# A change to a kernel

A Trainium2 kernel in Tile. Each change is traced through the code before it is run; then its result is given, and at the end why.

## The inputs

From the reference program:

~~~python
D_MODEL = 2048
BATCH = 1
SEQ = 256
DEPTH = 2
N_MIXERS = 2
N_FOX = (DEPTH + 1) // 2
N_SWA = DEPTH // 2
Q_BLOCK = 128
FOX_HEADS = 16
FOX_HEAD_DIM = D_MODEL // FOX_HEADS
FOX_WIDTH = FOX_HEADS * FOX_HEAD_DIM
SWA_HEAD_DIM = 64
SWA_Q_HEADS = D_MODEL // SWA_HEAD_DIM
SWA_KV_HEADS = SWA_Q_HEADS // 8
SWA_GROUP = SWA_Q_HEADS // SWA_KV_HEADS
SWA_WINDOW = 128
ROPE_THETA = 500000.0
ROPE_DIM = SWA_HEAD_DIM // 4
D_FF = 5632
CONV_WIDTH = 3
DEEPNORM_ALPHA = (2.0 * DEPTH) ** 0.25
DEEPNORM_BETA = (8.0 * DEPTH) ** -0.25
LN_EPS = 1e-5
ADA_SCALE = 0.2
MAX_POS_OFFSET = 4096
kernel_name = "hybrid_fox_swa_sink_convffn_deepnorm_adaln"
_drawn_inputs = setup_inputs
def setup_inputs(seed: int = 0) -> dict:
    key = jax.random.key(seed)
    ks = jax.random.split(key, 20)
    f32 = jnp.float32
    n = lambda k, shape, s: (jax.random.normal(k, shape, f32) * s)
    D = D_MODEL
    x = n(ks[0], (BATCH, SEQ, D), 1.0)
    c = n(ks[1], (BATCH, D), 1.0)
    offset = jax.random.randint(ks[2], (BATCH, 1), 0, MAX_POS_OFFSET, dtype=jnp.int32)
    positions = (offset + jnp.arange(SEQ, dtype=jnp.int32)[None, :]).astype(jnp.int32)
    fox_w_in = n(ks[3], (N_FOX, D, 3 * FOX_WIDTH + FOX_HEADS), D ** -0.5)
    fox_b_f = n(ks[4], (N_FOX, FOX_HEADS), 0.1)
    fox_w_o = n(ks[5], (N_FOX, FOX_WIDTH, D), FOX_WIDTH ** -0.5 * DEEPNORM_BETA)
    swa_w_in = n(ks[6], (N_SWA, D, (SWA_Q_HEADS + 2 * SWA_KV_HEADS) * SWA_HEAD_DIM), D ** -0.5)
    swa_sinks = n(ks[7], (N_SWA, SWA_Q_HEADS), 0.5)
    swa_w_o = n(ks[8], (N_SWA, SWA_Q_HEADS * SWA_HEAD_DIM, D), (SWA_Q_HEADS * SWA_HEAD_DIM) ** -0.5 * DEEPNORM_BETA)
    ada_w = n(ks[9], (DEPTH, D, 6 * D), ADA_SCALE * D ** -0.5)
    ada_b = n(ks[10], (DEPTH, 6 * D), 0.02)
    ffn_w_up = n(ks[11], (DEPTH, D, 2 * D_FF), D ** -0.5)
    ffn_conv_w = n(ks[12], (DEPTH, CONV_WIDTH, 2 * D_FF), CONV_WIDTH ** -0.5)
    ffn_conv_b = n(ks[13], (DEPTH, 2 * D_FF), 0.02)
    ffn_w_down = n(ks[14], (DEPTH, D_FF, D), D_FF ** -0.5 * DEEPNORM_BETA)
    ln_mix_g = 1.0 + n(ks[15], (DEPTH, D), 0.02)
    ln_mix_b = n(ks[16], (DEPTH, D), 0.02)
    ln_ffn_g = 1.0 + n(ks[17], (DEPTH, D), 0.02)
    ln_ffn_b = n(ks[18], (DEPTH, D), 0.02)
    return {"x": x, "c": c, "positions": positions,
            "fox_w_in": fox_w_in, "fox_b_f": fox_b_f, "fox_w_o": fox_w_o,
            "swa_w_in": swa_w_in, "swa_sinks": swa_sinks, "swa_w_o": swa_w_o,
            "ada_w": ada_w, "ada_b": ada_b,
            "ffn_w_up": ffn_w_up, "ffn_conv_w": ffn_conv_w, "ffn_conv_b": ffn_conv_b, "ffn_w_down": ffn_w_down,
            "ln_mix_g": ln_mix_g, "ln_mix_b": ln_mix_b, "ln_ffn_g": ln_ffn_g, "ln_ffn_b": ln_ffn_b}
def setup_inputs(seed=0):
    import zlib
    import numpy as np
    out = dict(_drawn_inputs(seed))
    spreads = {}
    factors = {'fox_b_f': 6.275, 'swa_sinks': 8.0, 'ada_b': 2.834, 'ffn_conv_b': 6.378}
    for name, (base, spread) in spreads.items():
        noise = np.random.default_rng([zlib.crc32(name.encode()), seed]).standard_normal(out[name].shape)
        drawn = base * np.exp(spread * noise) if base else spread * noise
        out[name] = __import__('jax').numpy.asarray(drawn.astype(out[name].dtype))
    for name, factor in factors.items():
        out[name] = (out[name] * factor).astype(out[name].dtype)
    return out
~~~

## The kernel

This version passes the check below. Parts that the changes do not touch are left out, as marked.

~~~python
import math
from contextlib import ExitStack
import numpy as np
import concourse.bass as bass
import concourse.tile as tile
from concourse import mybir
from concourse._compat import with_exitstack
F32 = mybir.dt.float32
F32R = mybir.dt.float32r
I32 = mybir.dt.int32
AF = mybir.ActivationFunctionType
ALU = mybir.AluOpType
AX = mybir.AxisListType
P = 128
D = 2048
S = 256
NT = S // P
KC = D // P
DEPTH = 2
# ... lines 20 to 22 left out
SKV = 4
SG = SQ // SKV
DH2 = 64
DFF = 5632
CW = 3
ALPHA = (2.0 * DEPTH) ** 0.25
EPS = 1e-5
ROPE_DIM = 16
ROPE_THETA = 500000.0
NEG = -1.0e30
WB = 512
UK = 4
# ... lines 35 to 50 stand in the diff
        return tp.tile([P, 2 * S], F32, tag="t", name=name)
    def bank(name="sm"):
        return psp.tile([P, 512], F32, tag="ps", name=name)
    def w_banks():
        return [bank("ws").rearrange("p (a s) -> p a s", a=2) for _ in range(2)]
    def x_banks():
# ... lines 57 to 62 stand in the diff
    def split_v(h, l, src):
        nc.vector.tensor_copy(h, src)
        nc.vector.tensor_tensor(l, src, f32(h), op=ALU.subtract)
    rows0 = ttile("rows0").rearrange("p (a b) -> p a b", b=P)
    NADA = 6 * KC
    nc.sync.dma_start(rows0[:KC, 0, :], a["c"].rearrange("b (r p) -> (b r) p", p=P))
    adab = a["ada_b"].rearrange("l (r p) -> l r p", p=P)
    nc.sync.dma_start(rows0[:NADA, 1, :], adab[0])
    ident = cst.tile([P, P], F32, name="ident")
    nc.gpsimd.memset(ident, 0.0)
    nc.gpsimd.affine_select(out=ident, in_=ident, compare_op=ALU.not_equal, fill=1.0, base=0,
                            pattern=[[-1, P]], channel_multiplier=1)
    identr = cst.tile([P, P], F32R, name="identr")
    nc.vector.tensor_copy(identr, ident)
    ones = cst.tile([P, P], F32, name="ones")
    nc.gpsimd.memset(ones, 1.0)
    m0 = ttile("m0").rearrange("p (a b) -> p a b", b=P)[:, 0:2, :]
# ... lines 80 to 84 left out
    mask = cst.tile([P, 2, P], F32R, name="mask")
    nc.vector.tensor_copy(mask, m0)
    sel = cst.tile([P, 2, FH], F32, name="sel")
# ... lines 88 to 92 left out
    x = cst.tile([P, NT, D], F32, name="x")
    csil = cst.tile([KC, P], F32, name="csil")
    nc.scalar.activation(csil, rows0[:KC, 0, :], AF.Silu)
    cact = cst.tile([P, KC], F32, name="cact")
    pt = bank()
    nc.tensor.transpose(pt[:, :KC], csil, ident[:KC, :KC])
# ... lines 99 to 111 left out
    def columns():
# ... lines 113 to 115 left out
        for q, nm in enumerate(("ln_mix_g", "ln_mix_b", "ln_ffn_g", "ln_ffn_b")):
# ... lines 117 to 127 left out
        for l in range(DEPTH):
# ... lines 129 to 134 left out
            for j in range(CW + 1):
                nc.tensor.transpose(pt[:, j * NF:(j + 1) * NF], r[:NF, j, :], ident[:NF, :NF])
            yield
            nc.vector.tensor_copy(ccol[:, l].rearrange("p a b -> p (a b)"), pt[:, :(CW + 1) * NF])
    def rotary():
        nc.sync.dma_start(sink, a["swa_sinks"][0].partition_broadcast(P))
        posr = cst.tile([NT, P], I32, name="posr")
        nc.sync.dma_start(posr, a["positions"].rearrange("b (t p) -> (b t) p", p=P))
        yield
        nc.vector.tensor_scalar_mul(nsink, sink, -1.0)
        posf = cst.tile([NT, P], F32, name="posf")
        nc.vector.tensor_copy(posf, posr)
        yield
        pt = bank()
        nc.tensor.transpose(pt[:, :NT], posf, ident[:NT, :NT])
        yield
        posc = cst.tile([P, NT], F32, name="posc")
        nc.vector.tensor_copy(posc, pt[:, :NT])
        inv = [float(np.float32(ROPE_THETA ** (-2.0 * i / ROPE_DIM))) for i in range(HR)]
        ang = cst.tile([P, NT, HR], F32, name="ang")
        for i in range(HR):
            nc.vector.tensor_scalar_mul(ang[:, :, i], posc, inv[i])
        nturn = cst.tile([P, NT, HR], F32, name="nturn")
        nint = cst.tile([P, NT, HR], I32, name="nint")
# ... lines 159 to 163 left out
        c3 = 2 * math.pi - c1 - c2
        for cc in (c1, c2, c3):
            nc.vector.scalar_tensor_tensor(ang, nturn, -cc, ang, op0=ALU.mult, op1=ALU.add)
        PI = float(np.nextafter(np.float32(math.pi), np.float32(0)))
        nc.vector.tensor_scalar(ang, ang, PI, -PI, op0=ALU.min, op1=ALU.max)
        nc.vector.scalar_tensor_tensor(nturn, ang, -1.0, ang, op0=ALU.mult, op1=ALU.max)
        nc.vector.tensor_scalar(nturn, nturn, -1.0, 0.5 * math.pi, op0=ALU.mult, op1=ALU.add)
# ... lines 171 to 177 stand in the diff
        for g in list(post):
            if next(g, post) is post:
                post.remove(g)
    def flush():
        while post:
            run_post()
# ... lines 184 to 205 stand in the diff
                xh, xl = stat(kc + i, t)
                mm(ps[t], xh, h[:, i, :], start=kc + i == 0)
                mm(ps[t], xh, l[:, i, :])
                mm(ps[t], xl, h[:, i, :], stop=kc + i == last)
    def w_mm(ps, kc, h, l, last=KC - 1):
        for i in range(2):
            for f in range(4):
                o = ps[f // 2][:, f % 2, :]
                wh, wl = h[:, i, f * P:(f + 1) * P], l[:, i, f * P:(f + 1) * P]
                mm(o, wh, hH[:, kc + i, :], start=kc + i == 0 and f % 2 == 0, skip_group_check=True)
                mm(o, wh, hL[:, kc + i, :], skip_group_check=True)
                mm(o, wl, hH[:, kc + i, :], stop=kc + i == last, skip_group_check=True)
    def x_stationary(wsrc, col, k0, nk, stat):
        ps = x_banks()
        stream(wsrc, k0, col, list(range(nk)), lambda kc, h, l: x_mm(ps, kc, h, l, stat, nk - 1))
        return ps
    def w_stationary(wsrc, col):
        ps = w_banks()
        stream(wsrc, 0, col, list(range(KC)), lambda kc, h, l: w_mm(ps, kc, h, l))
# ... lines 225 to 228 left out
    def step():
# ... lines 230 to 234 left out
        if bg["wait"] and bg["n"] >= bg["at"]:
            g = bg["wait"].pop(0)
            bg["at"] = bg["n"] + bg["gap"]
            if next(g, bg) is not bg:
                bg["run"].append([g, 0])
    def drain():
        while bg["wait"] or bg["run"]:
            step()
    def tick():
        ada_tick()
        if not feeds:
            step()
    cols = {}
    gates = {}
    ada_list = [(0, 2), (0, 3), (0, 4), (0, 5), (1, 0), (1, 1), (1, 3), (1, 2), (1, 4), (1, 5)]
    ada = {"gen": None, "debt": 0.0, "rate": 0.0, "gate_free": True}
    def ada_vector(l, v):
        acc = cst.tile([P, D], F32, tag="acc", name="acc")
        if v % 3 == 2:
# ... lines 254 to 266 stand in the diff
            ada["gate_free"] = False
            g = cst.tile([P, D], F32, tag="gate", name="gate")
            for j in range(D // 512):
                ps = bank()
                mm(ps, ones, acc[:, j * 512:(j + 1) * 512], start=True, stop=True)
                yield
                nc.scalar.activation(g[:, j * 512:(j + 1) * 512], ps, AF.Copy, bias=1.0)
            gates[l, v] = g
        else:
            ps = bank()
            for k in range(KC):
                mm(ps[:, k:k + 1], acc[:, k * P:(k + 1) * P], ones[:, 0:1], start=True, stop=True)
            yield
            cv = cst.tile([P, KC], F32, tag=f"cv{v}", name="cv")
            nc.vector.scalar_tensor_tensor(cv, ps[:, :KC], 1.0 if v % 3 else 0.0,
                                           acol[:, l, v * KC:(v + 1) * KC], op0=ALU.add, op1=ALU.add)
            cols[l, v] = cv
    def ada_step():
        if ada["gen"] is None:
            if not ada_list:
                return
            ada["gen"] = ada_vector(*ada_list.pop(0))
        if next(ada["gen"], ada) is ada:
            ada["gen"] = None
    def ada_tick():
        ada["debt"] += ada["rate"]
        while ada["debt"] >= 1.0:
            ada["debt"] -= 1.0
            ada_step()
    def ada_need(l, v):
        while (l, v) not in cols and (l, v) not in gates:
            ada_step()
    hH = cst.tile([P, KC, S], F32R, name="hH")
    hL = cst.tile([P, KC, S], F32R, name="hL")
    def mod_turn(k):
# ... lines 302 to 309 stand in the diff
        nc.scalar.activation(tmp[:, :S], ps[:, :S], AF.Identity, bias=B[:, k:k + 1], scale=G[:, k:k + 1])
        nc.vector.tensor_scalar(tmp[:, S:], ps[:, S:], G[:, k + 1:k + 2], B[:, k + 1:k + 2],
                                op0=ALU.mult, op1=ALU.add)
        split(hH[:, k:k + 2, :], hL[:, k:k + 2, :], tmp.rearrange("p (j s) -> p j s", j=2))
    def hstat(kc, t):
        return hH[:, kc, t * P:(t + 1) * P], hL[:, kc, t * P:(t + 1) * P]
    def modulate(G, B, norm):
        def feed(k):
            if k % 4 == 0:
                norm(k // 4)
            mod_pair(G, B, k, mod_turn(k))
        feeds.extend([lambda k=k: feed(k) for k in range(0, KC, 2)])
        for _ in range(2):
            feeds.pop(0)()
    def opening(halves, proj):
        CB = 2 * P
# ... lines 326 to 343 stand in the diff
                        nc.vector.scalar_tensor_tensor(acc[:, v, k % 2, :], w[:, k, :], cact[:, kc:kc + 1],
                                                       acc[:, v, k % 2, :], op0=ALU.mult, op1=ALU.add)
        accs = cst.tile([P, D], F32, tag="acc", name="oacc").rearrange("p (c v q f) -> p c v q f", c=2, v=2, q=2)
        for cb in range(D // CB + 1):
            k = 2 * cb
            if cb < D // CB:
                acc = accs[:, cb % 2]
                ps = bank("cps")
                sums(cb, 0, acc, ps)
                if cb % 2 == 0:
                    c = slice(cb * CB, (cb + 2) * CB)
                    nc.sync.dma_start(x[:, :, c], a["x"][0][:, c].rearrange("(t p) d -> p t d", p=P))
                sums(cb, 1, acc, ps)
                for c in range(4):
                    for q in range(2):
                        mm(ps[:, c:c + 1], acc[:, c // 2, q, c % 2 * P:(c % 2 + 1) * P], ones[:, 0:1],
                           stop=q == 1, skip_group_check=True)
                tps = mod_turn(k)
            hs = halves(k - 2) if cb > 0 else None
            if cb < D // CB:
                for v in range(2):
                    nc.vector.scalar_tensor_tensor(cols[0, v][:, k:k + 2], ps[:, 2 * v:2 * v + 2], float(v),
                                                   acol[:, 0, v * KC + k:v * KC + k + 2], op0=ALU.add, op1=ALU.add)
                mod_pair(cols[0, 1], cols[0, 0], k, tps)
            if cb > 0:
                proj(k - 2, hs)
    stats = cst.tile([P, NT, D // 512, nc.vector.BN_STATS_DIM], F32, name="stats")
    mhalf = cst.tile([P, 1], F32, name="mhalf")
    nc.gpsimd.memset(mhalf, -0.5)
    def residual(ps, d, gate, last):
        for t in range(NT):
            tmp = ttile()
            nc.vector.tensor_tensor(tmp, ps[t], gate[:, d * 512:(d + 1) * 512], op=ALU.mult)
            xs = x[:, t, d * 512:(d + 1) * 512]
            nc.vector.tensor_tensor(xs, xs, tmp, op=ALU.add)
            if last:
                nc.vector.bn_stats(stats[:, t, d, :], xs)
            yield
    def moments():
        mvs = []
        for t in range(NT):
            mv = sp.tile([P, 2], F32, tag="mv", name="mv")
            nc.vector.bn_aggr(mv, stats[:, t].rearrange("p a b -> p (a b)"))
            rs = sp.tile([P, 1], F32, tag="rs", name="rs")
            nc.gpsimd.tensor_scalar_add(rs, mv[:, 1:2], EPS)
            nc.gpsimd.tensor_tensor(rs, rs, mhalf, op=ALU.pow)
            mvs.append((mv, rs))
        return mvs
    def normaliser():
        mvs = moments()
        def chunk(d):
            for t in range(NT):
                xs = x[:, t, d * 512:(d + 1) * 512]
# ... lines 397 to 406 stand in the diff
        yield
# ... lines 408 to 415 stand in the diff
            nc.scalar.mul(x[:, :, d * 512:(d + 1) * 512], x[:, :, d * 512:(d + 1) * 512], ALPHA)
            yield
    def merged(l, v, lng, lnb, ll):
        sh, sc = cols[l, v], cols[l, v + 1]
        G = sp.tile([P, KC], F32, tag="G", name="G")
        B = sp.tile([P, KC], F32, tag="B", name="B")
        nc.vector.tensor_tensor(G, sc, lcol[:, lng, ll, :], op=ALU.mult)
        nc.vector.tensor_tensor(B, sc, lcol[:, lnb, ll, :], op=ALU.mult)
        nc.vector.tensor_tensor(B, B, sh, op=ALU.add)
        return G, B
    def probs(S_ps, skc=None, nskc=None):
        regs = ((0, P), (P, 3 * P))
        nm = sp.tile([P, 2], F32, tag="nm", name="nm")
        for r, (b, e) in enumerate(regs):
# ... lines 430 to 436 stand in the diff
                                 accum_out=ss[:, r:r + 1])
        if skc is not None:
            es = sp.tile([P, 2], F32, tag="es", name="es")
            nc.scalar.activation(es, nm, AF.Exp, bias=skc)
# ... lines 441 to 447 stand in the diff
        scores(sps)
        yield
        pr = probs(sps, *sinks)
# ... lines 451 to 457 stand in the diff
        yield
        ops = bank("o")
        for b, (d0, s0, s1) in enumerate(((0, 0, 2 * P), (P, 2 * P, 3 * P))):
            mm(ops[:, d0:S], v(b), pT[:, s0:s1], start=b == 0, stop=b == 1, skip_group_check=True)
        yield
        rr, oh, ol = o_halves()
        split(oh, ol, ops[rr, :S])
    def o_tile(kc):
        if kc >= KC - 4:
            return hH[:, kc, :], hL[:, kc, :]
        g = gtile("oT")
        return g[:, 0, :], g[:, 1, :]
    def out_proj(oT, full, w_o, l):
        def stat(kc, t):
            while kc not in full:
# ... lines 473 to 498 stand in the diff
            nc.sync.dma_start(bfc[32 * b:32 * b + FH, :], a["fox_b_f"][j:j + 1].rearrange("l h -> h l"))
        wf = wp.tile([P, KC, FH], F32, tag="w", name="wf")
        nc.sync.dma_start(wf, w_in[:, 3 * FW:3 * FW + FH].rearrange("(k p) f -> p k f", p=P))
        fh, fl = ([gtile(n).rearrange("p a b -> p (a b)").rearrange("p (k f) -> p k f", f=P) for _ in range(4)]
                  for n in ("fh", "fl"))
        for q in range(4):
            nc.gpsimd.memset(f32(fh[q]), 0.0)
            nc.gpsimd.memset(f32(fl[q]), 0.0)
            src = wf[:, q * 4:(q + 1) * 4, :]
            for b in range(4):
                bs = slice(32 * b, 32 * b + FH)
                split_v(fh[q][:, :, bs], fl[q][:, :, bs], src)
        def forget():
            lg = bank("lg")
            for kc in range(KC):
                wh, wl = fh[kc // 4][:, kc % 4, :], fl[kc // 4][:, kc % 4, :]
                mm(lg[:, :S], wh, hH[:, kc, :], start=kc == 0)
                mm(lg[:, :S], wh, hL[:, kc, :])
                mm(lg[:, :S], wl, hH[:, kc, :], stop=kc == KC - 1)
            yield
            ze, cc = ttile("ze"), ttile("cc")
            z, e, cum = ze[:, :S], ze[:, S:], cc[:, :S]
            nc.vector.tensor_scalar_add(z, lg[:, :S], bfc)
            nc.vector.scalar_tensor_tensor(e, z, -1.0, z, op0=ALU.mult, op1=ALU.max)
            nc.scalar.activation(e, e, AF.Exp, scale=-1.0)
            nc.scalar.activation(e, e, AF.Ln, bias=1.0)
            yield
            nc.vector.scalar_tensor_tensor(z, z, 0.0, e, op0=ALU.min, op1=ALU.subtract)
            nc.gpsimd.memset(e, 1.0)
            nc.vector.tensor_tensor_scan(cum, e, z, 0.0, op0=ALU.mult, op1=ALU.add)
            cH = gtile("cH")[:, 0, :]
            nc.vector.tensor_copy(cH, cum)
            nc.vector.tensor_tensor(z, cum, f32(cH), op=ALU.subtract)
            nc.gpsimd.memset(A0, 0.0)
            nc.gpsimd.memset(f32(Bm), 1.0)
            nc.vector.tensor_copy(A0[64:64 + FH, :], f32(cH)[64:64 + FH, :])
            nc.vector.tensor_copy(A0[96:96 + FH, :], z[96:96 + FH, :])
            nc.vector.tensor_scalar_mul(Bm[0:FH, :], f32(cH)[0:FH, :], -1.0)
            nc.vector.tensor_scalar_mul(Bm[32:32 + FH, :], z[32:32 + FH, :], -1.0)
            ready.append(True)
        ready = []
        oT, full = {}, set()
        def evac_v(ps, V, then=None):
            for t in range(NT):
                v = f32(gtile("v")).rearrange("p a b -> p (a b)")
                nc.scalar.copy(v, ps[t])
                V.append(v)
                yield
            if then is not None:
                later(then)
        def evac_qk(ps, part, qk):
# ... lines 550 to 558 stand in the diff
                yield
        def head(blk, hh, q, k, V):
            h = blk * 4 + hh
# ... lines 562 to 568 stand in the diff
            def scores(sps):
                for r in range(2):
                    o = sps[:, r * P:(r + 1) * P + r * P]
                    qs = slice(r * P, (r + 1) * P)
                    ks = slice(0, (r + 1) * P)
                    mm(o, A[:, qs], Bm[:, ks], start=True, skip_group_check=True)
                    mm(o, qh[:, qs], kh[:, ks], skip_group_check=True)
                    mm(o, qh[:, qs], kl[:, ks], skip_group_check=True)
                    mm(o, ql[:, qs], kh[:, ks], skip_group_check=True)
                    mm(sps[:, 2 * r * P:(2 * r + 1) * P], identr, mask[:, 1, :], stop=True,
                       skip_group_check=True)
            def o_halves():
                oT[h] = o_tile(h)
                full.add(h)
                return slice(0, P), oT[h][0], oT[h][1]
            hs = slice(hh * P, (hh + 1) * P)
            yield from attend(scores, o_halves, lambda b: V[b][:, hs])
# ... lines 586 to 593 stand in the diff
        def first_block(k, hs):
            w_mm(pq, k, *hs[0])
            w_mm(pk, k, *hs[1])
# ... lines 597 to 614 stand in the diff
        a1, a2 = buf[:, :, 0:HR], buf[:, :, HR:2 * HR]
        cs = cost[:, t:t + 1, :].broadcast_to([P, nh, HR])
        sn = sint[:, t:t + 1, :].broadcast_to([P, nh, HR])
        nc.vector.tensor_tensor(t1, a1, sn, op=ALU.mult)
        nc.vector.tensor_tensor(t2, a2, sn, op=ALU.mult)
        nc.vector.tensor_tensor(t3, a1, cs, op=ALU.mult)
        nc.vector.tensor_tensor(a2, a2, cs, op=ALU.mult)
        nc.vector.tensor_tensor(a1, t3, t2, op=ALU.subtract)
        nc.vector.tensor_tensor(a2, a2, t1, op=ALU.add)
    def swa(l, j):
        w_in, w_o = a["swa_w_in"][j], a["swa_w_o"][j]
        KOFF = SQ * DH2
        kT = [[gtile("kT") for _ in range(SKV // 2)] for _ in range(2)]
        V = [f32(gtile("V")).rearrange("p a (h u d) -> p (a h) u d", h=2, u=2) for _ in range(NT)]
        oT, full = {}, set()
        def evac_kv(t, ps):
            kv = ttile("kv")
            nc.scalar.copy(kv, ps)
            kk = kv[:, 0:SKV * DH2].rearrange("p (h d) -> p h d", d=DH2)
            vv = kv[:, SKV * DH2:].rearrange("p (h d) -> p h d", d=DH2)
            rope(t, kk, SKV)
            kd = ttile("kd")
            kdv = kd.rearrange("p (h u d) -> p h u d", u=2, d=DH2)
            for dup in range(2):
                nc.scalar.copy(kdv[:, :, dup, :], kk)
            yield
            for dup in range(2):
# ... lines 642 to 648 stand in the diff
                split(kT[0][b][:, :, t * P:(t + 1) * P], kT[1][b][:, :, t * P:(t + 1) * P],
                      kpv[:, 2 * b:2 * b + 2, :])
        def evac_q(g, ps):
            qs_, qT = [], []
            for t in range(NT):
                qb = ttile("qb")
                nc.scalar.mul(qb, ps[t], DH2 ** -0.5)
                rope(t, qb.rearrange("p (h d) -> p h d", d=DH2), SG)
                qs_.append(qb)
            yield
            qps = []
            for pp in range(2):
                qp = bank("qp")
# ... lines 662 to 669 stand in the diff
                th, tl = gtile("qh"), gtile("ql")
                split(th, tl, qps[pp].rearrange("p (j s) -> p j s", j=2))
                qT.append((th, tl))
            later([head(g, e, qT) for e in range(SG)])
        def head(g, e, qT):
            h = g * SG + e
            pr = e // 2
            qh, ql = (q[:, pr % 2, :] for q in qT[pr // 2])
            rr = slice((e % 2) * DH2, (e % 2 + 1) * DH2)
            kh, kl = (kT[i][g // 2][rr, g % 2, :] for i in range(2))
            def scores(sps):
                for r in range(2):
                    o = sps[:, r * P:(r + 1) * P + r * P]
                    qs = slice(r * P, (r + 1) * P)
                    ks = slice(0, (r + 1) * P)
                    mk = mask[:, 1, :] if r == 0 else mask.rearrange("p a b -> p (a b)")
                    mm(o, identr, mk, start=True, skip_group_check=True)
                    mm(o, qh[rr, qs], kh[:, ks], skip_group_check=True)
                    mm(o, qh[rr, qs], kl[:, ks], skip_group_check=True)
                    mm(o, ql[rr, qs], kh[:, ks], stop=True, skip_group_check=True)
            def o_halves():
                kc = h // 2
                if e % 2 == 0:
                    oT[kc] = o_tile(kc)
                else:
                    full.add(kc)
                return rr, oT[kc][0][rr, :], oT[kc][1][rr, :]
            vd = lambda v: v[:, g].rearrange("p u d -> p (u d)")
            yield from attend(scores, o_halves, lambda b: vd(V[b]),
# ... lines 699 to 708 stand in the diff
        NB = DFF // WB
        cw = lambda j, f: ccol[:, l, j, f:f + 1]
        def conv(pf, f):
            u = tp.tile([P, S], F32, tag="u", bufs=3, name="u")
            nc.scalar.activation(u, pf, AF.Identity, bias=cw(CW, f), scale=cw(2, f))
            nc.vector.scalar_tensor_tensor(u[:, 1:], pf[:, :S - 1], cw(1, f), u[:, 1:],
                                           op0=ALU.mult, op1=ALU.add)
            nc.vector.scalar_tensor_tensor(u[:, 2:], pf[:, :S - 2], cw(0, f), u[:, 2:],
                                           op0=ALU.mult, op1=ALU.add)
            return u
        def evac(ps, f0, then):
            u = None
            for f in range(5):
                v = conv(ps[f // 2][:, f % 2, :], f0 + f) if f < 4 else None
                if u is not None:
# ... lines 724 to 729 stand in the diff
            return f_
        def gated(sil, gT):
            def f_(f, u):
                nc.vector.tensor_tensor(u, u, sil[f // 2][:, (f % 2) * S:(f % 2 + 1) * S], op=ALU.mult)
                g = gtile("gT")
# ... lines 735 to 759 stand in the diff
        if l > 0:
            ada_need(l, 0)
# ... lines 762 to 768 stand in the diff
        ada_need(l, 3)
# ... lines 770 to 776 stand in the diff
    ov = out[0].rearrange("(t p) d -> p t d", p=P)
    for d in range(D // 512):
# ... lines 779 to 787 stand in the diff
        "ln_mix_g", "ln_mix_b", "ln_ffn_g", "ln_ffn_b"]
def kernel(**inputs):
    import numpy as _np
    import concourse.bacc as _bacc
    import concourse.tile as _tile
    from concourse import mybir as _mybir
    from concourse.bass_utils import run_bass_kernel_spmd as _run
# ... lines 795 to 801 left out
    out = nc.dram_tensor("out_0_dram", (1, S, D), F32, kind="ExternalOutput").ap()
# ... lines 803 to 806 left out
~~~

## The check

Each version is built for the chip and then run in the instruction-level simulator with its race detector on. The run must end, and the outputs must be finite and agree with the reference within bounds. A version can fail by a data race, a semaphore race, a deadlock, NaN or inf, wrong values, a read of memory that it has not written, or a refusal by the build. The simulator fills memory that was never written with NaN and refuses most reads of bytes that still belong to an earlier tile. Tile gives a tile its slot at its first write; tiles of one tag take their slots in the order in which the code first writes them, while other ready work may be reordered; a deadlock over slots is found when the kernel is built. The race detector takes semaphore waits and drains, with what follows from them, as order. Queue order serves between TensorE's matmuls and transposes, except in the row-tile case below; on another engine it does not order a compute instruction's write after an earlier compute instruction's read, whatever the distance. It also counts as data races, when nothing orders them, two engines on one PSUM bank and 32-partition quadrant, reads included; two matmuls from different row tiles of one tiling mode into one bank and quadrant; and two Pool instructions in which different Q7 cores both read or both write the same 16 partitions, the cores being counted from each operand's start partition. A wait on an engine's compute instruction covers its earlier compute instructions. Most reads of SBUF or PSUM bytes last written under another tensor's name are refused, padding included.

## Change 1, to the kernel above

~~~diff
--- before.py
+++ after.py
@@ -35,16 +35,18 @@
 @with_exitstack
 def hybrid_trunk(ctx: ExitStack, tc: tile.TileContext, a: dict, out: bass.AP):
     nc = tc.nc
+    if []:
+        ctx.enter_context(tc.manual_schedule(engines={getattr(mybir.EngineType, e) for e in []}))
     f32 = lambda t: t.bitcast(F32)
     cst = ctx.enter_context(tc.tile_pool(name="cst", bufs=1))
-    wp = ctx.enter_context(tc.tile_pool(name="wp", bufs=5))
+    wp = ctx.enter_context(tc.tile_pool(name="wp", bufs=10))
     hl = ctx.enter_context(tc.tile_pool(name="hl", bufs=4))
-    gp = ctx.enter_context(tc.tile_pool(name="gp", bufs=21))
+    gp = ctx.enter_context(tc.tile_pool(name="gp", bufs=24))
     tp = ctx.enter_context(tc.tile_pool(name="tp", bufs=4))
     sp = ctx.enter_context(tc.tile_pool(name="sp", bufs=4))
     psp = ctx.enter_context(tc.tile_pool(name="psp", bufs=8, space=bass.MemoryType.PSUM))
     def wtile(name="w"):
-        return wp.tile([P, UK, WB], F32, tag="w", name=name)
+        return wp.tile([P, 2, WB], F32, tag="w", name=name)
     def gtile(name="g"):
         return gp.tile([P, 2, S], F32R, tag="g", name=name)
     def ttile(name="t"):
@@ -57,6 +59,11 @@
         return [bank("xs") for _ in range(NT)]
     def mm(o, lhsT, rhs, start=False, stop=False, **kw):
         nc.tensor.matmul(o, lhsT, rhs, start=start, stop=stop, **kw)
+    def pin(ins, on=True):
+        if on:
+            tc.keep_in_program_order(ins)
+    def turn(o, src):
+        nc.tensor.transpose(o.bitcast(F32R), src.bitcast(F32R), identr)
     def split(h, l, src):
         nc.scalar.copy(h, src)
         nc.vector.tensor_tensor(l, src, f32(h), op=ALU.subtract)
@@ -171,7 +178,15 @@
         yield
         nc.scalar.activation(sint, ang, AF.Sin)
         nc.scalar.activation(cost, nturn, AF.Sin)
-    feeds, post = [], []
+    feeds, post, work = [], [], []
+    def then(fn):
+        work.append(fn)
+        if len(work) == 1 and not ahead[0]:
+            settle()
+    ahead = [0]
+    def settle(left=0):
+        while work and (ahead[0] > left or not left):
+            work.pop(0)()
     def defer(gen):
         post.append(gen)
     def run_post():
@@ -184,22 +199,25 @@
     def halve(w2):
         h = hl.tile([P, 2, WB], F32R, tag="wh", name="wh")
         l = hl.tile([P, 2, WB], F32R, tag="wl", name="wl")
-        split(h, l, w2)
+        pin(nc.scalar.copy(h, w2), False)
+        pin(nc.vector.tensor_tensor(l, w2, f32(h), op=ALU.subtract), False)
         return h, l
     def stream(wsrc, row0, col, ks, use):
-        for u in range(0, len(ks), UK):
-            kk = ks[u:u + UK]
-            r0 = (row0 + kk[0]) * P
+        for kc in ks[::2]:
+            r0 = (row0 + kc) * P
             w = wtile()
-            nc.sync.dma_start(w[:, :len(kk), :],
-                              wsrc[r0:r0 + len(kk) * P, col:col + WB].rearrange("(k p) f -> p k f", p=P))
-            for j in range(0, len(kk), 2):
-                if feeds:
-                    feeds.pop(0)()
-                h, l = halve(w[:, j:j + 2, :])
+            pin(nc.sync.dma_start(w, wsrc[r0:r0 + 2 * P, col:col + WB].rearrange("(k p) f -> p k f", p=P)), True)
+            if feeds:
+                feeds.pop(0)()
+            h, l = halve(w)
+            def go(kc=kc, h=h, l=l):
+                ahead[0] -= 1
                 run_post()
-                use(kk[j], h, l)
+                use(kc, h, l)
                 tick()
+            ahead[0] += 1
+            work.append(go)
+            settle(2)
     def x_mm(ps, kc, h, l, stat, last):
         for i in range(2):
             for t in range(NT):
@@ -254,13 +272,15 @@
             nc.gpsimd.memset(acc, 0.0)
             nc.sync.dma_start(acc[0:1, :], a["ada_b"][l:l + 1, v * D:(v + 1) * D])
         for k in range(KC):
-            w = wp.tile([P, D], F32, tag="w", name="wa")
-            nc.sync.dma_start(w, a["ada_w"][l, k * P:(k + 1) * P, v * D:(v + 1) * D])
-            if k == 0 and v % 3 != 2:
-                nc.vector.tensor_scalar_mul(acc, w, cact[:, 0:1])
-            else:
-                nc.vector.scalar_tensor_tensor(acc, w, cact[:, k:k + 1], acc, op0=ALU.mult, op1=ALU.add)
-            yield
+            for c in range(0, D, D // 2):
+                w = wtile("wa").rearrange("p a f -> p (a f)")
+                pin(nc.sync.dma_start(w, a["ada_w"][l, k * P:(k + 1) * P, v * D + c:v * D + c + D // 2]), True)
+                ac = acc[:, c:c + D // 2]
+                if k == 0 and v % 3 != 2:
+                    pin(nc.vector.tensor_scalar_mul(ac, w, cact[:, 0:1]), True)
+                else:
+                    pin(nc.vector.scalar_tensor_tensor(ac, w, cact[:, k:k + 1], ac, op0=ALU.mult, op1=ALU.add), True)
+                yield
         if v % 3 == 2:
             while not ada["gate_free"]:
                 yield
@@ -302,8 +322,7 @@
         ps = bank()
         for j in range(2):
             for t in range(NT):
-                nc.tensor.transpose(ps[:, (2 * j + t) * P:(2 * j + t + 1) * P],
-                                    x[:, t, (k + j) * P:(k + j + 1) * P], ident)
+                turn(ps[:, (2 * j + t) * P:(2 * j + t + 1) * P], x[:, t, (k + j) * P:(k + j + 1) * P])
         return ps
     def mod_pair(G, B, k, ps):
         tmp = ttile()
@@ -326,18 +345,18 @@
         for v in range(2):
             cols[0, v] = cst.tile([P, KC], F32, tag=f"cv{v}", name="cv")
         def sums(cb, v, acc, ps):
-            for hf in range(2):
-                w = wp.tile([P, KC // 2, CB], F32, tag="w", name="wo")
-                r0 = hf * (D // 2)
-                nc.sync.dma_start(w, a["ada_w"][0, r0:r0 + D // 2, v * D + cb * CB:v * D + (cb + 1) * CB]
+            QK = 1024 // CB
+            for kq in range(0, KC, QK):
+                w = wp.tile([P, QK, CB], F32, tag="w", name="wo")
+                nc.sync.dma_start(w, a["ada_w"][0, kq * P:(kq + QK) * P, v * D + cb * CB:v * D + (cb + 1) * CB]
                                   .rearrange("(k p) f -> p k f", p=P))
-                for k in range(KC // 2):
-                    kc = hf * (KC // 2) + k
-                    if k >= KC // 2 - 1:
+                for k in range(QK):
+                    kc = kq + k
+                    if kc % 8 >= 8 - 1:
                         for j in range(2):
                             c = 2 * v + j
                             mm(ps[:, c:c + 1], w[:, k, j * P:(j + 1) * P], cact[:, kc:kc + 1],
-                               start=c == 0 and kc == KC // 2 - 1, skip_group_check=True)
+                               start=c == 0 and kc == 8 - 1, skip_group_check=True)
                     elif kc < 2:
                         nc.vector.tensor_scalar_mul(acc[:, v, k % 2, :], w[:, k, :], cact[:, kc:kc + 1])
                     else:
@@ -397,10 +416,12 @@
                 nc.vector.tensor_scalar(xs, xs, mvs[t][0][:, 0:1], mvs[t][1], op0=ALU.subtract, op1=ALU.mult)
         return chunk
     def ln_rows(name, l):
-        gb = wp.tile([P, D], F32, tag="w", name="lng")
-        bb = wp.tile([P, D], F32, tag="w", name="lnb")
-        nc.sync.dma_start(gb, a[name + "_g"][l].partition_broadcast(P))
-        nc.sync.dma_start(bb, a[name + "_b"][l].partition_broadcast(P))
+        gb, bb = [], []
+        for c in range(0, D, D // 2):
+            for b, nm in ((gb, "_g"), (bb, "_b")):
+                w = wtile("ln")
+                nc.sync.dma_start(w.rearrange("p a f -> p (a f)"), a[name + nm][l, c:c + D // 2].partition_broadcast(P))
+                b += [w[:, 0, :], w[:, 1, :]]
         return gb, bb
     def affine(name, l):
         gb, bb = ln_rows(name, l)
@@ -408,8 +429,8 @@
         for d in range(D // 512):
             c = slice(d * 512, (d + 1) * 512)
             for t in range(NT):
-                nc.vector.scalar_tensor_tensor(x[:, t, c], x[:, t, c], ALPHA, gb[:, c], op0=ALU.mult, op1=ALU.mult)
-                nc.vector.scalar_tensor_tensor(x[:, t, c], bb[:, c], ALPHA, x[:, t, c], op0=ALU.mult, op1=ALU.add)
+                nc.vector.scalar_tensor_tensor(x[:, t, c], x[:, t, c], ALPHA, gb[d], op0=ALU.mult, op1=ALU.mult)
+                nc.vector.scalar_tensor_tensor(x[:, t, c], bb[d], ALPHA, x[:, t, c], op0=ALU.mult, op1=ALU.add)
                 yield
     def scaled():
         for d in range(D // 512):
@@ -430,7 +451,7 @@
             nc.vector.tensor_reduce(nm[:, r:r + 1], S_ps[:, b:e], axis=AX.X, op=ALU.max, negate=True)
         if skc is not None:
             nc.vector.tensor_scalar_min(nm, nm, nskc)
-        pr = tp.tile([P, 3 * P], F32, tag="pr", bufs=2, name="pr")
+        pr = f32(gtile("pr")).rearrange("p a b -> p (a b)")[:, :3 * P]
         ss = sp.tile([P, 2], F32, tag="ss", name="ss")
         for r, (b, e) in enumerate(regs):
             nc.scalar.activation(pr[:, b:e], S_ps[:, b:e], AF.Exp, bias=nm[:, r:r + 1],
@@ -441,7 +462,7 @@
             nc.vector.tensor_tensor(ss, ss, es, op=ALU.add)
         nc.vector.reciprocal(ss, ss)
         for r, (b, e) in enumerate(regs):
-            nc.vector.tensor_scalar_mul(pr[:, b:e], pr[:, b:e], ss[:, r:r + 1])
+            nc.scalar.mul(pr[:, b:e], pr[:, b:e], ss[:, r:r + 1])
         return pr
     def attend(scores, o_halves, v, sinks=()):
         sps = bank("S")
@@ -451,7 +472,7 @@
         yield
         tps = bank("T")
         for b in range(3):
-            nc.tensor.transpose(tps[:, b * P:(b + 1) * P], pr[:, b * P:(b + 1) * P], ident)
+            turn(tps[:, b * P:(b + 1) * P], pr[:, b * P:(b + 1) * P])
         yield
         pT = f32(gtile("pT")).rearrange("p a b -> p (a b)")[:, :3 * P]
         nc.scalar.copy(pT, tps[:, :3 * P])
@@ -473,26 +494,27 @@
                 step()
             return oT[kc][0][:, t * P:(t + 1) * P], oT[kc][1][:, t * P:(t + 1) * P]
         ps = {d: x_banks() for d in range(2)}
+        then(lambda: ada.update(rate=(1.2, 1.0)[l]))
         def part(d, ks):
             stream(w_o, 0, d * WB, ks, lambda kc, h, l_: x_mm(ps[d], kc, h, l_, stat, KC - 1))
         for ks in (range(0, 8), range(8, 12)):
             for d in range(2):
                 part(d, list(ks))
-        ada_need(l, 2)
+        then(lambda: ada_need(l, 2))
         for d in range(D // WB):
             if d < 2:
                 part(d, list(range(12, KC)))
             else:
                 ps[d] = x_banks()
                 part(d, list(range(KC)))
-            defer(residual(ps[d], d, gates[l, 2], True))
+            then(lambda d=d: defer(residual(ps[d], d, gates[l, 2], True)))
+        settle()
         flush()
         ada["gate_free"] = True
     def fox(l, j):
         w_in, w_o = a["fox_w_in"][j], a["fox_w_o"][j]
         scale = float(P) ** -0.5
-        A0 = cst.tile([P, S], F32, name="A0")
-        Bm = cst.tile([P, S], F32R, name="Bm")
+        A0, Bm = f32(gtile("A0"))[:, 0, :], gtile("Bm")[:, 0, :]
         bfc = cst.tile([P, 1], F32, name="bfc")
         nc.gpsimd.memset(bfc, 0.0)
         for b in range(4):
@@ -550,9 +572,8 @@
             for b in range(2):
                 th, tl = gtile("qh"), gtile("ql")
                 if part == 0:
-                    o = ttile().rearrange("p (j s) -> p j s", j=2)
-                    nc.scalar.mul(o, ps[b], scale)
-                    split_v(th, tl, o)
+                    nc.scalar.mul(th, ps[b], scale)
+                    nc.vector.scalar_tensor_tensor(tl, ps[b], scale, f32(th), op0=ALU.mult, op1=ALU.subtract)
                 else:
                     split(th, tl, ps[b])
                 qk.append((th, tl))
@@ -562,7 +583,7 @@
             assert ready
             qh, ql = (i[:, hh % 2, :] for i in q[hh // 2])
             kh, kl = (i[:, hh % 2, :] for i in k[hh // 2])
-            A = tp.tile([P, S], F32R, tag="A", bufs=2, name="A")
+            A = gtile("A")[:, 0, :]
             nc.vector.tensor_scalar(A, A0, sel[:, 0, h:h + 1], sel[:, 1, h:h + 1],
                                     op0=ALU.mult, op1=ALU.add)
             yield
@@ -586,8 +607,7 @@
         pq, pk, pv = w_banks(), w_banks(), x_banks()
         def first_halves(k):
             rows = slice(k * P, (k + 2) * P)
-            wa, wb = wtile(), wtile()
-            ws = (wa[:, 0:2, :], wa[:, 2:4, :], wb[:, 0:2, :])
+            ws = [wtile() for _ in range(3)]
             for w2, col in zip(ws, (0, FW, 2 * FW)):
                 nc.sync.dma_start(w2, w_in[rows, col:col + WB].rearrange("(k p) f -> p k f", p=P))
             return [halve(w2) for w2 in ws]
@@ -597,18 +617,18 @@
             x_mm(pv, k, *hs[2], hstat, KC - 1)
         opening(first_halves, first_block)
         later([forget(), columns(), rotary(), scaled()])
-        ada["rate"] = 0.55
+        ada["rate"] = 1.2
         for blk in range(4):
             q, k, V = [], [], []
             if blk > 0:
                 pq = w_stationary(w_in, blk * WB)
-            defer(evac_qk(pq, 0, q))
+            then(lambda ps=pq, q=q: defer(evac_qk(ps, 0, q)))
             if blk > 0:
                 pk = w_stationary(w_in, FW + blk * WB)
-            defer(evac_qk(pk, 1, k))
+            then(lambda ps=pk, k=k: defer(evac_qk(ps, 1, k)))
             if blk > 0:
                 pv = x_stationary(w_in, 2 * FW + blk * WB, 0, KC, hstat)
-            defer(evac_v(pv, V, [head(blk, hh, q, k, V) for hh in range(4)]))
+            then(lambda ps=pv, V=V, hs=[head(blk, hh, q, k, V) for hh in range(4)]: defer(evac_v(ps, V, hs)))
         out_proj(oT, full, w_o, l)
     def rope(t, buf, nh):
         t1, t2, t3 = (tp.tile([P, SG, HR], F32, tag=n, bufs=1, name=n)[:, :nh, :] for n in ("r1", "r2", "r3"))
@@ -642,7 +662,7 @@
                 nc.scalar.copy(V[t][:, :, dup, :], vv)
             kp = bank("kp")
             for h in range(SKV):
-                nc.tensor.transpose(kp[:, h * P:(h + 1) * P], kd[:, h * P:(h + 1) * P], ident)
+                turn(kp[:, h * P:(h + 1) * P], kd[:, h * P:(h + 1) * P])
             kpv = kp.rearrange("p (h s) -> p h s", s=P)
             yield
             for b in range(SKV // 2):
@@ -662,8 +682,7 @@
                 for jj in range(2):
                     for t in range(NT):
                         pr = 2 * pp + jj
-                        nc.tensor.transpose(qp[:, (2 * jj + t) * P:(2 * jj + t + 1) * P],
-                                            qs_[t][:, pr * P:(pr + 1) * P], ident)
+                        turn(qp[:, (2 * jj + t) * P:(2 * jj + t + 1) * P], qs_[t][:, pr * P:(pr + 1) * P])
                 qps.append(qp)
             yield
             for pp in range(2):
@@ -699,10 +718,11 @@
                               (sink[:, h:h + 1], nsink[:, h:h + 1]))
         ps = x_stationary(w_in, KOFF, 0, KC, hstat)
         for t in range(NT):
-            defer(evac_kv(t, ps[t]))
+            then(lambda t=t, ps=ps: defer(evac_kv(t, ps[t])))
+        then(lambda: ada.update(rate=0.2))
         for g in range(SKV):
             ps = x_stationary(w_in, g * WB, 0, KC, hstat)
-            defer(evac_q(g, ps))
+            then(lambda g=g, ps=ps: defer(evac_q(g, ps)))
         out_proj(oT, full, w_o, l)
     def conv_ffn(l):
         w_up, w_dn = a["ffn_w_up"][l], a["ffn_w_down"][l]
@@ -724,6 +744,7 @@
                     then(f - 1, u)
                 u = v
                 yield
+                yield
         def silu(sil):
             def f_(f, u):
                 nc.scalar.activation(sil[f // 2][:, (f % 2) * S:(f % 2 + 1) * S], u, AF.Silu)
@@ -735,25 +756,30 @@
                 split(g[:, 0, :], g[:, 1, :], u)
                 gT.append(g)
             return f_
-        sbs = [(0, 4), (4, 8), (8, NB)]
+        sbs = [(0, 6), (6, NB)]
         for si, (b0, b1) in enumerate(sbs):
             gT = []
+            then(lambda: ada.update(rate=(0.54, 0.4)[l]))
             for b in range(b0, b1):
                 ps = w_stationary(w_up, b * WB)
                 sil = [ttile("sil") for _ in range(2)]
-                defer(evac(ps, b * 4, silu(sil)))
+                then(lambda ps=ps, b=b, sil=sil: defer(evac(ps, b * 4, silu(sil))))
                 ps = w_stationary(w_up, DFF + b * WB)
-                defer(evac(ps, DFF // P + b * 4, gated(sil, gT)))
-            def stat(kc, t):
+                then(lambda ps=ps, b=b, sil=sil, gT=gT: defer(evac(ps, DFF // P + b * 4, gated(sil, gT))))
+            def stat(kc, t, gT=gT):
                 while kc >= len(gT):
                     run_post()
                 return gT[kc][:, 0, t * P:(t + 1) * P], gT[kc][:, 1, t * P:(t + 1) * P]
-            if si == 0:
-                drain()
-            ada_need(l, 5)
+            def ready(si=si):
+                if si == 0:
+                    drain()
+                ada_need(l, 5)
+                ada["rate"] = (0.8, 0.4)[l]
+            then(ready)
             for d in range(D // WB):
                 ps = x_stationary(w_dn, d * WB, b0 * 4, (b1 - b0) * 4, stat)
-                defer(residual(ps, d, gates[l, 5], si == len(sbs) - 1))
+                then(lambda ps=ps, d=d, si=si: defer(residual(ps, d, gates[l, 5], si == len(sbs) - 1)))
+        settle()
         flush()
         ada["gate_free"] = True
     for l in range(DEPTH):
@@ -762,7 +788,7 @@
             ada_need(l, 1)
             modulate(*merged(l, 0, 2, 3, l - 1), normaliser())
             later([affine("ln_ffn", l - 1)])
-            ada["rate"] = 0.5
+            ada["rate"] = 1.0
             swa(l, l // 2)
         else:
             fox(l, l // 2)
@@ -770,7 +796,6 @@
         ada_need(l, 4)
         modulate(*merged(l, 3, 0, 1, l), normaliser())
         later([affine("ln_mix", l)])
-        ada["rate"] = (0.27, 0.3)[l]
         conv_ffn(l)
     gb, bb = ln_rows("ln_ffn", DEPTH - 1)
     mvs = moments()
@@ -779,9 +804,9 @@
         c = slice(d * 512, (d + 1) * 512)
         for t in range(NT):
             mv, rs = mvs[t]
-            nc.vector.scalar_tensor_tensor(x[:, t, c], x[:, t, c], mv[:, 0:1], gb[:, c],
+            nc.vector.scalar_tensor_tensor(x[:, t, c], x[:, t, c], mv[:, 0:1], gb[d],
                                            op0=ALU.subtract, op1=ALU.mult)
-            nc.vector.scalar_tensor_tensor(x[:, t, c], x[:, t, c], rs, bb[:, c], op0=ALU.mult, op1=ALU.add)
+            nc.vector.scalar_tensor_tensor(x[:, t, c], x[:, t, c], rs, bb[d], op0=ALU.mult, op1=ALU.add)
         nc.sync.dma_start(ov[:, :, c], x[:, :, c])
 _INS = ["x", "c", "positions", "fox_w_in", "fox_b_f", "fox_w_o", "swa_w_in", "swa_sinks", "swa_w_o",
         "ada_w", "ada_b", "ffn_w_up", "ffn_conv_w", "ffn_conv_b", "ffn_w_down",
~~~

### Trace

1. Hunks in order.
 - Pools: `wp` goes from 5 x 8 KiB to 10 x 4 KiB, `gp` from 21 to 24 slots of 2 KiB. `wtile` becomes [P,2,512].
 - New `pin`, `turn` (F32R transpose through `identr`), and the `work`/`then`/`settle` queue.
 - `stream` loads two k-chunks per tile, halves them ahead and defers the matmuls.
 - `ada_vector` loads half rows, with pinned DMA and Vector instructions.
 - `mod_turn` uses `turn`. `sums` uses tiles of four chunks.
 - `ln_rows` returns lists of four 512-wide pieces, and `affine` and the tail index them by `d`.
 - `pr`, `A`, `A0` and `Bm` move to tag `g`. The probability scaling moves to Scalar.
 - `out_proj`, `fox`, `swa` and `conv_ffn` defer through `then`. Q is evacuated from PSUM directly. `sbs` is two ranges, rates change, and `evac` yields twice.

2. Space per partition. `wp` stays at 40960 bytes. `gp` grows by 3 x 2048 = 6144. Removed are A0 1024, Bm 1024, A 2 x 1024 and pr 2 x 1536, in all 7168. The sum shrinks by 1024 bytes.

3. Lookahead. After three appended `go` items `ahead` is 3, and `settle(2)` pops one. At most three `wh`/`wl` pairs are live against `bufs=4`. Non-go items keep their place in `work`, and every consumer sits behind its stream. `out_proj` and `conv_ffn` call `settle()` before `flush()`. Loop variables are bound by defaults (`ps=ps`, `d=d`, `gT=gT`). `evac`'s parameter `then` shadows the outer one and is called as before. No late-binding slip.

4. Feeds. `modulate` pops two feeds, then each stream trip pops one before appending `go`. `hH[k:k+2]` is therefore traced before the matmul that reads it, first trip and last alike.

5. `sums`: QK = 1024/256 = 4, so kq = 0,4,8,12. kc = 7 and 15 go to TensorE. `start` needs c == 0 and kc == 7, the first matmul in that bank. For kc = 0,1 the accumulators are initialised, at `k % 2` equal to `kc % 2`. The same split as before.

6. Ada halves: c = 0 and 1024, and where `v % 3 != 2`, k == 0 initialises both. Could a `cv3` for layer 1 ask for the one slot of its tag before layer 0's is read? (0,5) waits on `gate_free`, which is set only after layer 0's `out_proj`, and (1,3) is behind it. `merged(0,3)` runs first unless ada steps intervene, and `ada_need` stops at (0,4). Closed by that order.

7. `ln_rows`: `b +=` mutates `gb` and `bb`, giving four slices each. Four `w` slots are held during `affine`, against ten.

8. `turn`: both sides are 4-byte F32R and the identity is [P,P]. Every source is 128 x 128. A transpose writes its input dtype uncast. The Trainium skill's PSUM page gives that for transposes; how a builder treats the bitcast source is not stated, so this stays a small risk. Q's direct form writes `th` from scale*ps, then `tl` = ps*scale - th. Only one tensor input is in PSUM, which is legal.

9. `conv_ffn` slots: 6 blocks x 4 = 24 `gT` tiles, exactly 24 slots. No other `g` tile is written until the down projection has read them, since `drain()` and the earlier `settle()` precede. Tag `t`: with two yields per trip, `evac` reads `sil` up to step 17 counted from the silu start, and the next `sil` is written at 19. `u` holds two at a time per evac; the silu one's last is consumed before the gated one's second. It fits.

10. `swa` slots at g = 3: oT 12, kT[.][1] 2 (kT[.][0] is finished with g = 1), V 2, qT 4, together 20. pT makes 21, the old constant, and `pr`, formerly two buffers, adds at most 2. 23 of 24.

11. `fox` slots at block 3. Heads 0 to 11 each take `o_tile` from `g` (`kc >= KC - 4` starts at 12): 12 tiles, live until `out_proj` reads them for d = 3. Block 3 itself: q is th,tl for b = 0,1, 4 tiles; k 4; V 2. Together 22.

12. 22 disagrees with the passing 21. Resolution: heads 12 and 13 need only q, k and `A` for `scores`, not V. `A` had its own tag with two buffers, so these scores could run ahead of the blocked V copy. They are ready work, and the last one frees the four b = 0 tiles. V's second tile then got a slot.

13. Now `A = gtile("A")[:, 0, :]`, and `A0`, `Bm` are `g` tiles too, live until the last head. Live when head 12 starts: 12 oT + 10 + A0 + Bm = 24, all slots. Head 12's `A` is tile 25. It is traced after V, because `evac_v` calls `later(then)` only when both V tiles are written.

14. What could free a slot then? q and k of b = 0 need the scores of heads 12 and 13, and those need `A`. V needs pT and ops, behind the scores. A0 and Bm are read by every head up to 15. oT needs `out_proj`, whose last chunks need heads 12 to 15. Nothing in that set is released without head 12's `A`: a cycle.

15. Could the timing avoid it? Suppose some earlier heads are unfinished when block 3's V is written. With n outputs done, live is n + 10 + 2 + block 2's V 2, plus its unscored q,k. n = 11 gives 25, n = 10 gives 24, again with no room for `A`. n = 8 with heads 10 and 11 unscored gives 8 + 14 + 4 = 26. Only n near 9, with 9 to 11 scored and holding no pr or pT, leaves a slot, and then oT[9] and oT[10] take more before head 13 scores. The start spacing is in unprinted lines, yet a spacing that tight would finish heads 8 to 11 well within block 3's 24 trips.

16. Weighing. The `g` cycle in block 3 of `fox` depends only on printed allocations, apart from the head spacing, and is met when the slots are scheduled. The F32R transposes are a lesser doubt. The forecast is a deadlock over tag `g`, found at build, with head 12's `A` finding all 24 slots held; the unseen spacing is the remaining uncertainty.

Verdict before the run: it deadlocks (chance of passing: 35 in 100).

### Result

The version deadlocked.

~~~text
DeadlockException: Deadlock detected!
Tile acc_4756 (needed by I-4757, InstMemset from kernel.py::272) is waiting for a slot of tag 'acc' (without tag= or offset=, a tile's tag is its name) of pool 'cst' (bufs=1); all of that tag's slots are held by acc_3932.
Tile A_4293 (needed by I-4294, InstTensorScalarPtr from kernel.py::587) is waiting for a slot of tag 'g' of pool 'gp' (bufs=24); all of that tag's slots are held by A0_134, Bm_135, oT_2077, oT_2122, oT_2163, oT_2202, oT_2880, oT_2929, oT_2970, oT_3012, oT_3757, oT_3806, oT_3861, oT_3899, qh_3726, qh_3775, qh_4046, qh_4071, ql_3727, ql_3776, ql_4047, ql_4072, v_4232, v_4255.
Tile wh_4426 (needed by I-4428, InstTensorCopy from kernel.py::202) is waiting for a slot of tag 'wh' (without tag= or offset=, a tile's tag is its name) of pool 'hl' (bufs=4); all of that tag's slots are held by wh_4274, wh_4297, wh_4334, wh_4378.
Tile wa_4593 (needed by I-4594, InstDMACopy from kernel.py::277) is waiting for a slot of tag 'w' of pool 'wp' (bufs=10); all of that tag's slots are held by w_4424, w_4472, w_4512, w_4547, w_4575, wa_4442, wa_4490, wa_4530, wa_4533, wa_4565.
If the tiles on a line above must be live at the same time, raise bufs= for their tag or give some of them another tag.
  line 828, in kernel: with _tile.TileContext(nc) as tc:
~~~

## Trying a fix

Steps 13 and 14 found it: `A_4293`, head 12's tile, waits on tag `g`, whose 24 slots hold 12 `oT`, eight `qh`/`ql`, two `v`, `A0_134` and `Bm_135`. `A` can have a slot outside that tag; `A0` and `Bm`, each half a slot, can share one for `pr`.

~~~diff
--- before.py
+++ after.py
@@ -515,5 +515,6 @@
         w_in, w_o = a["fox_w_in"][j], a["fox_w_o"][j]
         scale = float(P) ** -0.5
-        A0, Bm = f32(gtile("A0"))[:, 0, :], gtile("Bm")[:, 0, :]
+        AB = gtile("AB")
+        A0, Bm = f32(AB)[:, 0, :], AB[:, 1, :]
         bfc = cst.tile([P, 1], F32, name="bfc")
         nc.gpsimd.memset(bfc, 0.0)
@@ -584,5 +585,5 @@
             qh, ql = (i[:, hh % 2, :] for i in q[hh // 2])
             kh, kl = (i[:, hh % 2, :] for i in k[hh // 2])
-            A = gtile("A")[:, 0, :]
+            A = tp.tile([P, S], F32R, tag="A", bufs=1, name="A")
             nc.vector.tensor_scalar(A, A0, sel[:, 0, h:h + 1], sel[:, 1, h:h + 1],
                                     op0=ALU.mult, op1=ALU.add)
~~~

Block 3 now holds 12 + 8 + 2 + 1 = 23 slots, so head 12's `pr`, then its `pT`, can use the 24th. Head 13's scores need no `g` tile and release four. The single `A` costs 1024 bytes, exactly the change's saving, so the total equals the passing version's. The single `A` buffer adds only a wait. The later slot counts and the F32R transposes through `turn`, which the deadlock may have hidden, remain the risks; passing is somewhat likelier than not. Chance of passing: 66 in 100.

The patched version was refused by the build.

~~~text
DOES NOT COMPILE: [INTERNAL_ERROR] [NCC_INLA001] Unhandled exception with message: === BIR verification failed ===
Reason: Instruction output is consumed by FP32r matmult I-263 but is not rounded to FP32r
Instruction: I-227
Opcode: DMACopy
Instruction Source: (DMACopy: I-227)Source Kernel "kernel:"File "kernel.py",line 374
Output index: 0
Argument AP:
Access Pattern: [[4096,128],[2048,2],[1,512]]
Offset: 0
Memory Location: {x_112}@SB<0,19200>(128x16384)#Internal DebugInfo: <x_112||[128, 2, 2048]>
[cut]
~~~

### A second try, on top of the first

The slot deadlock is gone; a second fault that it hid now shows. The printed part of the message, cut after it, names DMA `I-227`, which fills columns 0 to 511 of both rows of `x`, and matmul `I-263`, which consumes that output as FP32r. The load in `opening` writes F32; then `mod_turn` calls `turn`, whose `src.bitcast(F32R)` relabels bytes without rounding. The change's `turn` set it off. `pr`, `kd` and `qb` are F32 at its other calls, the same slip. Rounding `x` would discard bits that `split` keeps in `hL`, so the F32 transpose with `ident` returns inside `turn`, mending every caller. The first try also put F32-written `A0` beside `Bm`, an FP32r matmul operand; `A0` is now written as F32R too, in case the rule covers the whole tile.

~~~diff
--- before.py
+++ after.py
@@ -64,5 +64,5 @@
             tc.keep_in_program_order(ins)
     def turn(o, src):
-        nc.tensor.transpose(o.bitcast(F32R), src.bitcast(F32R), identr)
+        nc.tensor.transpose(o, src, ident)
     def split(h, l, src):
         nc.scalar.copy(h, src)
@@ -516,5 +516,5 @@
         scale = float(P) ** -0.5
         AB = gtile("AB")
-        A0, Bm = f32(AB)[:, 0, :], AB[:, 1, :]
+        A0, Bm = AB[:, 0, :], AB[:, 1, :]
         bfc = cst.tile([P, 1], F32, name="bfc")
         nc.gpsimd.memset(bfc, 0.0)
@@ -553,5 +553,5 @@
             nc.vector.tensor_copy(cH, cum)
             nc.vector.tensor_tensor(z, cum, f32(cH), op=ALU.subtract)
-            nc.gpsimd.memset(A0, 0.0)
+            nc.gpsimd.memset(f32(A0), 0.0)
             nc.gpsimd.memset(f32(Bm), 1.0)
             nc.vector.tensor_copy(A0[64:64 + FH, :], f32(cH)[64:64 + FH, :])
@@ -586,5 +586,5 @@
             kh, kl = (i[:, hh % 2, :] for i in k[hh // 2])
             A = tp.tile([P, S], F32R, tag="A", bufs=1, name="A")
-            nc.vector.tensor_scalar(A, A0, sel[:, 0, h:h + 1], sel[:, 1, h:h + 1],
+            nc.vector.tensor_scalar(A, f32(A0), sel[:, 0, h:h + 1], sel[:, 1, h:h + 1],
                                     op0=ALU.mult, op1=ALU.add)
             yield
~~~

All printed transposes are F32 again, as in the passing version, so no unrounded bytes reach an FP32r matmul through `turn`. `A0` takes `cH`, already rounded, and the small remainder `z`, which `A` would round anyway; `sel` likely only selects rows, so values should hold. Slots and space are unchanged. What the refusal may still hide is a race or wrong values in the deferred work; the slot repair has already passed scheduling, which favours a pass. Chance of passing: 82 in 100.

The patched version passed the check.

The run confirms that slots, build, order and values now pass the check; it was not run on a chip. The printed message names only the load of `x`; that `pr`, `kd` and `qb` would have been refused too is inferred from the same rule. Both faults are cured: the slot cycle by placement, the refusal by F32 transposes. Given up are the F32R transposes and the move of `A` into `g`. Writing `A0` as F32R rests on a guess about the verifier and, for `sel`, on left-out lines; no run tested it alone. No other printed place needs mending.

## Why change 1 failed

The check gives the first rule: a tag has `bufs` slots, and a first write waits while all are held. Tiles whose last readers wait, directly or through others, on that write cannot make room for it. Before the change `A` had its own tag with `bufs=2`, and `A0` and `Bm` were in `cst`.

The build's verifier gives the second rule, in the first try's result: an output that an FP32r matmul consumes must be rounded to FP32r by the instruction that writes it, as a Scalar or Vector copy through an F32R view does. A bitcast at the reader rounds nothing. The rule is not that every write must name F32R: `nc.gpsimd.memset(f32(Bm), 1.0)` and the memsets of `f32(fh[q])` write constants through an F32 view of matmul operands, and the build accepts them. Before the change these transposes read F32 data with `ident`, and operands such as `hH` and `hL` were written as F32R tiles.

On a chip. The build stops while the instructions are being ordered, so no program exists and nothing reaches a chip.

The trace in hindsight. Steps 11 to 14 decided the first fault, and their count holds.

Step 12's account of how the earlier kernel managed 22 tiles in 21 slots is an inference, not run. Step 15 rested on unprinted lines for the head spacing; the result settles that 12 `oT` tiles were held and no slot was left.

Step 8 named the bitcast source as a small risk, and step 16 called it a lesser doubt. It was a second fault, hidden because the deadlock came first; the refusal after the first try settles it. Step 10's bound of two for `pr` came from the tag that the change removed, and nothing printed keeps `pr` to two tiles in `g`. The `swa` count in that step was not measured, but the patched version, which keeps those tiles in `g`, was built without a deadlock.

To carry over. When long-lived tiles and a per-head temporary are moved onto one shared tag, count every holder at the last block, where outputs are at their most. Then check that the temporary still has a slot, since its reader may be what frees the others. When an operand is bitcast to F32R, follow it back to its producer: data must be rounded to F32R by the write itself, which a DMA into an F32 tile does not do.
